# A change to a kernel

A Trainium2 kernel in raw Bass. Each change is traced through the code before it is run; then its result is given, and at the end why.

## The inputs

From the reference program:

~~~python
D_MODEL = 2048
BATCH = 1
SEQ = 256
DEPTH = 1
DEC_BATCH = 8
DEC_SEQ = 1
PAST_LEN = 2048
PAGE_SIZE = 128
HEAD_DIM = 128
H_DN = 8
H_MOBA = 8
W_DN = H_DN * HEAD_DIM
W_MOBA = H_MOBA * HEAD_DIM
W_MIX = W_DN + W_MOBA
CONV_W = 4
CONV_CH = 3 * W_DN
DN_CHUNK = 64
MOBA_BLOCK = 256
MOBA_TOPK = 3
MOBA_Q_CHUNK = 16
N_BUCKETS = 32
MAX_DISTANCE = 128
N_MEM = 256
H_X = 4
W_X = H_X * HEAD_DIM
D_FF = -(-(8 * D_MODEL) // (3 * 256)) * 256
ALPHA = (2 * DEPTH) ** 0.25
BETA_INIT = (8 * DEPTH) ** -0.25
LN_EPS = 1e-5
RMS_EPS = 1e-6
L2_EPS = 1e-6
OFF_ZA = 3 * W_DN
OFF_BA = 4 * W_DN
OFF_AA = OFF_BA + H_DN
OFF_QB = OFF_AA + H_DN
OFF_KB = OFF_QB + W_MOBA
OFF_VB = OFF_KB + W_MOBA
W_IN_COLS = OFF_VB + W_MOBA
kernel_name = 'hybrid_gdn_moba_decoder_step'
~~~

The reference program's inputs, by name, type and shape:

~~~text
x_prompt: float32 [1, 256, 2048]
x_sample: float32 [8, 1, 2048]
cache_k: float32 [1, 160, 128, 8, 128]
cache_v: float32 [1, 160, 128, 8, 128]
cache_mem_k: float32 [1, 8, 256, 4, 128]
cache_mem_v: float32 [1, 8, 256, 4, 128]
state_dn: float32 [1, 8, 8, 128, 128]
state_conv: float32 [1, 8, 3, 3072]
page_table: int32 [8, 16]
mem_prompt: float32 [1, 256, 2048]
w_in: float32 [1, 2048, 7184]
dn_conv_w: float32 [1, 4, 3072]
dn_a_log: float32 [1, 8]
dn_dt_bias: float32 [1, 8]
dn_norm_w: float32 [1, 128]
w_out: float32 [1, 2048, 2048]
rel_bias: float32 [32, 8]
x_wq: float32 [1, 2048, 512]
x_wkv: float32 [1, 2048, 1024]
x_wo: float32 [1, 512, 2048]
ffn_w1: float32 [1, 2048, 11264]
ffn_w2: float32 [1, 5632, 2048]
ln_g: float32 [1, 3, 2048]
ln_b: float32 [1, 3, 2048]
~~~

## The kernel

This version passes the check below. Parts that the changes do not touch are left out, as marked.

~~~python
from contextlib import ExitStack
import math
import numpy as np
import concourse.bass as bass
from concourse import mybir
F32 = mybir.dt.float32
F32R = mybir.dt.float32r
I32 = mybir.dt.int32
U32 = mybir.dt.uint32
ACT = mybir.ActivationFunctionType
ALU = mybir.AluOpType
AXX = mybir.AxisListType.X
ds = bass.ds
P = 128
D_MODEL = 2048
KC = D_MODEL // P
SEQ = 256
NSAMP = 8
T = SEQ + NSAMP
H = 8
HX = 4
N_MEM = 256
PAST = 2048
PAGE = 128
PAGES = PAST // PAGE
BLOCKS = PAST // 256
TOPK = 3
# ... lines 28 to 36 left out
PARTS = 4
K_RING = 8
# ... lines 39 to 45 stand in the diff
    _at += _width
C_COLS = _at
def shape_constants():
    c = np.zeros((P, C_COLS), np.float32)
    def part(name):
# ... lines 51 to 57 stand in the diff
    part("tri")[:] = r[:, None] <= r[None, :]
    part("future")[:] = np.where(r[:, None] <= r[None, :], 0.0, NEG)
    part("ones")[:] = 1.0
# ... lines 61 to 79 left out
class Steps:
    def __init__(self, sem, names, start=0):
        self.sem, self.start = sem, start
# ... lines 83 to 85 left out
    def at(self, name, i=0):
# ... lines 87 to 89 left out
def wait(eng, steps, name, i=0):
    eng.wait_ge(steps.sem, steps.at(name, i))
def build(nc, a, o):
    ctx = ExitStack()
    with ctx:
        def sb(name, shape, dt=F32, stack=ctx):
            return stack.enter_context(nc.sbuf_tensor(name, shape, dt))
        def sem(name):
            return ctx.enter_context(nc.semaphore(name))
# ... lines 99 to 105 stand in the diff
            at, w = _C[name]
            return C[0:rows, at:at + w]
        ident, ones = const("ident"), const("ones")
# ... lines 109 to 118 left out
        qb = sb("qb", [P, H, T], stack=mix)
# ... lines 120 to 137 left out
        picked = sb("picked", [64, TOPK, BLOCKS], stack=mix)
        sraw = sb("sraw", [P, PAST], stack=mix)
        pj_flat = pj[:].rearrange("p a n -> p (a n)")
        x_in = pj_flat[:, 0:KC * T].rearrange("p (k n) -> p k n", k=KC)
        kv_flat = kv[:].rearrange("p a n -> p (a n)")
        at = 0
        def small(width, rows_=P):
# ... lines 145 to 163 left out
        z_flat = pj_flat[:, 24 * T:32 * T]
        qz = z_flat[:, 0:NSAMP * H * 32].rearrange("p (b h n) -> p b h n", b=NSAMP, h=H)
        at_ = 16 * T - 5 * T - 2 * SEQ
# ... lines 167 to 172 left out
        kring_flat = kring[:].rearrange("p r h t -> p (r h t)")
# ... lines 174 to 176 left out
        def two(index):
            at = 9 * 4 * P + index * 2 * P
# ... lines 179 to 182 left out
        def span(room, at, width, rows_=P):
            return room[0:rows_, at:at + width]
        probs = span(z_flat, 0, TOPK * 256 + 1, 64)
        own_diag = span(z_flat, 769, 64, 64)
        pstat = span(z_flat, 833, 3, 64)
# ... lines 188 to 196 stand in the diff
        so = span(C, LEVELS_AT + 576, 64).rearrange("p (h b) -> p h b", h=H)
        pown = span(z_flat, 2048, 64).rearrange("p (b h) -> p b h", b=NSAMP)
# ... lines 199 to 222 stand in the diff
        s_rooms += [[(pj_flat, 14 * T), (pj_flat, 22 * T)]]
        def state_half(b, half):
            room_, at = s_rooms[b][half]
            return span(room_, at, HALF).rearrange("p (h n) -> p h n", h=4)
        u_rows = span(chain, 10 * HALF, 256).rearrange("p (s n) -> p s n", s=2)
        v_rows = span(chain, 10 * HALF + 256, 256).rearrange("p (s n) -> p s n", s=2)
# ... lines 229 to 245 left out
        at = 0
        def room(width, rows_=P):
# ... lines 248 to 273 left out
        M = ctx.enter_context(nc.psum_tensor("M", [P, 6, 512], F32))
# ... lines 275 to 280 left out
        hi_done, raw_used, mm_done, psum_free = (sem(n) for n in ("hi_done", "raw_used", "mm_done", "psum_free"))
# ... lines 282 to 294 left out
        a_nrm = steps("a_nrm", ["q", "k"])
        a_pool = steps("a_pool", ["edge"])
# ... lines 297 to 304 stand in the diff
        b_act = steps("b_act", ["egb", "dec", "kcn", "u0", "s1", "u1", "sq", "oc", "log", "rsq"])
        b_dve = steps("b_dve", ["da", "qd", "at0", "rk", "kd", "qkd", "vb", "ct", "t1_0", "x_0", "y_1"] +
# ... lines 307 to 315 stand in the diff
        c_pe = steps("c_pe", ["tv", "sc", "tp", "oo"])
        c_act = steps("c_act", ["tv", "e", "tp"])
# ... lines 318 to 324 stand in the diff
        g_act = steps("g_act", ["r0", "r1"])
# ... lines 326 to 332 stand in the diff
        h_dve = steps("h_dve", ["g", "k", "s"])
        f_pe = steps("f_pe", ["rms", "read2", "read3"])
        f_act = steps("f_act", ["sq", "log", "rsq", "hi2", "hi3", "hi0", "hi1"])
        f_dve = steps("f_dve", ["ow", "lo2", "oz", "lo3", "lo0", "lo1"])
        k_full = [sem(f"k_full{s}") for s in range(K_RING)]
# ... lines 338 to 362 left out
        STAGES = {}
# ... lines 364 to 368 left out
        UNITS = 4 * (STAGES["a"][1] + STAGES["b"][1])
        KEY_UNITS = 4 * STAGES["a"][1]
# ... lines 371 to 384 left out
        def groups_at(u, end):
            group = 2 * (u - KEY_UNITS - 3) + end - 1
# ... lines 387 to 390 left out
        def load_unit(sp, turn, u, src, nk=KC):
# ... lines 392 to 397 left out
        def lower(eng, turn, u, nk=KC):
# ... lines 399 to 406 left out
        def products(pe, out, s, w_at, x_hi, x_lo, nk, before=lambda k: None, after=lambda k: None, done=None, order=(),
                     read=None, read_at=()):
# ... lines 409 to 421 left out
        def unit(pe, turn, u, x_hi, x_lo, width=T, nk=KC, before=lambda k: None, after=lambda k: None, order=(),
                 read=None, read_at=()):
# ... lines 424 to 427 left out
        def lower_half(eng, turn, u, half):
# ... lines 429 to 432 left out
            ins = eng.tensor_tensor(wl[:, u % 2, part], raw[:, u % 2, part], wh[:, u % 2, part].bitcast(F32), ALU.subtract)
# ... lines 434 to 451 left out
        KTAIL = 56 - 24
# ... lines 453 to 461 left out
        RH = lambda k: rx[:, 0, k, 0:T + 2] if k < FIRST_WIDE else wide_h[:, k - FIRST_WIDE, 0:T + 2]
        RL = lambda k: rx[:, 1, k, 0:T + 2] if k < FIRST_WIDE else wide_l[:, k - FIRST_WIDE, 0:T + 2]
# ... lines 464 to 467 left out
        def settle(eng):
            eng.wait_ge(d_const, 16)
        GROUPS = [("w1a", "w2a", 0, 16), ("w1b", "w2b", 16, 16), ("w1c", "w2c", 32, 12)]
        E_OUT = 16 * 3
        END = STAGES["w2c"][0] + STAGES["w2c"][1]
# ... lines 473 to 491 stand in the diff
            turn, n = STAGES["q"]
            sp.wait_ge(raw_used, 1)
            parts = [slice(per * g, per * (g + 1)) for g in range(PARTS)]
            first, second, third = (w_tile(a["w_in_t"], KTAIL + u) for u in range(3))
            for g, part in enumerate(parts):
                end = g == PARTS - 1
                sp.dma_start(x_in[:, part], a["x_t"][:, part]).then_inc(d_x[g], 16)
                sp.dma_start(raw[:, 0, part], first[:, part]).then_inc(raw_full[0] if end else d_w[g], 16)
# ... lines 500 to 503 left out
            sp.dma_start(C[:, 0:P], a["constants"][:, 0:P]).then_inc(d_eye, 16)
# ... lines 505 to 513 left out
            def load_pages(j, part=range(4)):
                _, pages = nc.values_load_multi_w_load_instructions(
# ... lines 516 to 521 left out
            for u in range(4, 4 * n):
                load_unit(sp, turn + u // 4, u % 4, w_tile(a["w_in_t"], KTAIL + u))
                half = u - 4
# ... lines 525 to 534 left out
            for u in range(KEY_UNITS):
                load_unit(sp, turn, u + 1, mixer_tile(u + 1))
                for j in bursts_at(u):
                    if j >= 2:
                        load_pages(j)
# ... lines 540 to 548 stand in the diff
                        sp.dma_start(state_half(b, s), a["state_dn"][0, b, 4 * s:4 * s + 4].rearrange("h d e -> d h e"))\
                          .then_inc(d_state[b // 4], 16)
# ... lines 551 to 573 stand in the diff
            sp.wait_ge(s_out, 64)
            sp.wait_ge(v_used, 14)
            load_states(4, 7)
            sp.wait_ge(v_used, 15)
            load_states(7, 8)
            ahead(46)
# ... lines 580 to 586 left out
            wait(sp, w_dve, "rows")
# ... lines 588 to 595 left out
            for name in ("wk", "xq", "wv"):
                turn, _ = STAGES[name]
                for u in range(4):
                    load_unit(sp, turn, u, w_tile(a[{"wk": "x_wk_t", "xq": "x_wq_t", "wv": "x_wv_t"}[name]], u))
            turn, _ = STAGES["xo"]
# ... lines 601 to 623 left out
        def _(pool):
# ... lines 625 to 641 left out
            def decays(p):
                if p:
                    wait(pool, b_dve, "ow", p - 1)
                nc.gpsimd.tensor_tensor(tg, over(const("tri")), g_hc[:, 2 * p:2 * p + 2].rearrange("p h c -> p (h c)")
                                        .unsqueeze(2).to_broadcast([P, 4, P]), ALU.mult).then_inc(b_mask.sem, 1)
            def level(p, l):
# ... lines 648 to 653 left out
                mask = C[:, _C["levels"][0] + l * P:_C["levels"][0] + (l + 1) * P]
                nc.gpsimd.tensor_tensor(cm, at0, over(mask), ALU.mult).then_inc(b_mask.sem, 1)
# ... lines 656 to 683 stand in the diff
            nc.gpsimd.memset(zk, 0.0).then_inc(e_pool.sem, 1)
            for s in range(2):
# ... lines 686 to 690 left out
            pool.dma_start(o["conv_kept"], a["state_conv"][0, :, 1:3]).then_inc(conv_kept, 16)
# ... lines 692 to 722 left out
        def _(act):
# ... lines 724 to 832 left out
            def decays(p):
                wait(act, b_dve, "da", p)
                if p:
                    act.wait_ge(s_out, 16 * p)
                nc.scalar.activation(egb, M[:, A_].rearrange("p (h c n) -> p h c n", h=2, c=2)[:, :, 1],
                                     ACT.Exp).then_inc(b_act.sem, 1)
                for w in range(4):
                    ins = nc.scalar.activation(dec[:, w], dec[:, w], ACT.Exp, bias=ngc[:, 2 * p + w // 2, w % 2:w % 2 + 1])
                ins.then_inc(b_act.sem, 1)
# ... lines 842 to 875 left out
            for u in range(UNITS):
# ... lines 877 to 879 left out
                if u == KEY_UNITS:
                    act.wait_ge(k_used, K_RING + NSAMP * PAGES)
                    nc.scalar.copy(sraw[0:64, 0:1024].rearrange("p (g n) -> p g n", g=2), M[0:64, 0:2]).then_inc(se_act.sem, 1)
# ... lines 883 to 887 left out
                elif u == KEY_UNITS + 2:
                    wait(act, n_pe, "sum")
                    nc.scalar.activation(smp_rs.rearrange("p c b -> p (c b)"), M[:, 1, 0:P], ACT.Ln, bias=L2_EPS).then_inc(n_act.sem, 1)
                    wait(act, n_act, "log")
# ... lines 892 to 898 stand in the diff
                    decays(p)
# ... lines 900 to 905 left out
                if u in (UNITS - 4, UNITS - 3):
                    s = u - (UNITS - 4)
                    wait(act, g_dve, "clear")
                    wait(act, g_pe, f"rows{s}")
                    for g in range(2):
                        ins = nc.scalar.copy(u_rows[32 * g:32 * g + 16, s], M[32 * g:32 * g + 16, 2 + s, 0:P])
                    ins.then_inc(g_act.sem, 1)
                if u == KEY_UNITS + 11:
# ... lines 914 to 921 stand in the diff
                    act.preload_act_table_set("natural_log_exp_and_others")
# ... lines 923 to 927 left out
                    wait(act, w_dve, "out")
                    for g in range(2):
                        wait(act, f_pe, f"read{2 + g}")
                        nc.scalar.copy(xh[:, 8 + 4 * g:12 + 4 * g], qb[:, 4 * g:4 * g + 4]).then_inc(f_act.sem, 1)
# ... lines 932 to 963 left out
            def layer_norm(i, before={}, after={}):
# ... lines 965 to 969 left out
                for g, part in enumerate(LN_PARTS):
# ... lines 971 to 973 left out
                    for k in range(part.start, part.stop):
                        ins = nc.scalar.activation(xf[:, k], xf[:, k], ACT.Identity, bias=ln_gb[:, 1, i, k:k + 1],
# ... lines 976 to 995 left out
            def memory_keys(u):
                turn, _ = STAGES["wk"]
                unit_done(act, turn, u)
                nc.scalar.copy(mem_k[:, u], psum_g[:, u % 2, 0:N_MEM]).then_inc(psum_free, 1)
            turn, _ = STAGES["wk"]
# ... lines 1001 to 1014 left out
            for h in range(HX):
                for t in range(2):
                    w = 2 * h + t
                    ins = nc.scalar.activation(xatt_p[:, w * 256:(w + 1) * 256], M[:, h, t * 256:(t + 1) * 256], ACT.Exp,
# ... lines 1019 to 1042 left out
            def raw_upper(chunks):
                for k in chunks:
                    ins = nc.scalar.activation(RH(k)[:, 0:T], xf[:, k], ACT.Copy, scale=ln_gb[:, 0, 1, k:k + 1])
# ... lines 1046 to 1130 left out
        def _(dve):
# ... lines 1132 to 1252 left out
                    vec(nc.vector.tensor_tensor(dec, bank4(A_), over(const("future")), ALU.add))
# ... lines 1254 to 1319 left out
            def pick_blocks():
# ... lines 1321 to 1328 left out
                nc.vector.tensor_copy(best_f, best_i).then_inc(se_dve.sem, 1)
                wait(dve, se_dve, "best_f")
                nc.vector.tensor_tensor(picked[:], best_f[:, 0:TOPK].unsqueeze(2).to_broadcast([64, TOPK, BLOCKS]),
                                        const("iota", 64).unsqueeze(1).to_broadcast([64, TOPK, BLOCKS]),
                                        ALU.is_equal).then_inc(se_dve.sem, 1)
            def pick_pages():
                wait(dve, se_dve, "picked")
                wait(dve, s_act, "ptab")
                for half in range(2):
                    last = nc.vector.tensor_tensor(
                        pick_page[:, :, half], picked[:],
                        ptab[:].rearrange("p (n s) -> p s n", s=2)[:, half:half + 1].to_broadcast([64, TOPK, BLOCKS]), ALU.mult)
                last.then_inc(se_dve.sem, 1)
                wait(dve, se_dve, "pick")
# ... lines 1343 to 1350 stand in the diff
                                               ALU.mult).then_inc(n_dve.sem, 1)
                nc.vector.tensor_tensor(smp[:, 8:16], smp[:, 8:16], smp_rs[:, 8:16], ALU.mult).then_inc(n_dve.sem, 1)
            def own_products():
                dve.wait_ge(psum_free, 4 * turn + KEY_UNITS + 2)
                nc.vector.tensor_tensor(prod.rearrange("p b h -> p h b"), qb[:, :, SEQ:T], kv[:, 0:8, SEQ:T],
                                        ALU.mult).then_inc(e_dve.sem, 1)
            def last_page():
                nc.vector.scalar_tensor_tensor(sraw[0:64, 15 * P:], sraw[0:64, 15 * P:], brow[:, 128:129], brow[:, 0:P],
                                               ALU.subtract, ALU.add).then_inc(e_dve.sem, 1)
                wait(dve, e_dve, "last")
            def gather_blocks(first, last):
                for n_ in range(first, last):
                    block_n = sraw[0:64, 256 * n_:256 * (n_ + 1)]
                    if n_:
                        wait(dve, e_dve, f"c{n_ - 1}")
                    for j in range(TOPK):
                        dst = probs[:, 256 * j:256 * (j + 1)]
                        if n_ == 0:
                            ins = nc.vector.tensor_scalar(dst, block_n, picked[:, j, 0:1], None, ALU.mult)
                        else:
                            ins = nc.vector.scalar_tensor_tensor(dst, block_n, picked[:, j, n_:n_ + 1], dst, ALU.mult, ALU.add)
                    ins.then_inc(e_dve.sem, 1)
            def largest():
                wait(dve, e_pe, "own")
                nc.vector.scalar_tensor_tensor(probs[:, 768:769], M[0:64, 0, 448:449], brow[:, 128:129], brow[:, 129:130],
                                               ALU.subtract, ALU.add).then_inc(e_dve.sem, 1)
                wait(dve, e_dve, "own")
                nc.vector.tensor_reduce(pstat[:, 0:1], probs, AXX, ALU.max, negate=True).then_inc(e_dve.sem, 1)
            def probabilities():
                wait(dve, e_act, "exp")
                nc.vector.reciprocal(pstat[:, 2:3], pstat[:, 1:2]).then_inc(e_dve.sem, 1)
                wait(dve, e_dve, "rsum")
                nc.vector.tensor_scalar(probs, probs, pstat[:, 2:3], None, ALU.mult).then_inc(e_dve.sem, 1)
                wait(dve, e_dve, "norm")
                nc.vector.tensor_scalar(own_diag, ident[0:64, 0:64], probs[:, 768:769], None, ALU.mult).then_inc(e_dve.sem, 1)
            def spread(b):
                if b:
                    dve.wait_ge(v_used, 2 * b)
# ... lines 1389 to 1395 stand in the diff
                nc.vector.tensor_reduce(astat[:, 0, 1:2], M[:, 1, P:3 * P], AXX, ALU.max, negate=True).then_inc(c_dve.sem, 1)
# ... lines 1397 to 1402 left out
            def head_out(j):
                wait(dve, c_pe, "oo", j)
                nc.vector.tensor_copy(qb[:, j, 0:SEQ], M[:, D_, 256:512]).then_inc(c_dve.sem, 1)
            def gated(j):
                wait(dve, z_act, "z", j)
                wait(dve, b_dve, "ow", j // 2)
                nc.vector.tensor_tensor(pj[:, j, 0:SEQ], pj[:, j, 0:SEQ], zt[:, j % 2], ALU.mult).then_inc(z_dve.sem, 1)
# ... lines 1410 to 1432 left out
            def sample_rows(s):
                wait(dve, g_pe, f"rows{s}")
                for g in range(2, 4):
                    ins = nc.vector.tensor_copy(u_rows[32 * g:32 * g + 16, s], M[32 * g:32 * g + 16, 2 + s, 0:P])
                ins.then_inc(g_dve.sem, 1)
# ... lines 1438 to 1441 left out
            def value_rows():
# ... lines 1443 to 1457 stand in the diff
                step = lambda c: delta(p, 4 * r + c) if p >= 0 else None
# ... lines 1459 to 1461 left out
                if u == KEY_UNITS + 3:
# ... lines 1463 to 1475 left out
                if u == KEY_UNITS + 3:
                    spread(0)
                    nc.vector.tensor_copy(pown.rearrange("p b h -> p (b h)"), M[:, 0, 384:448]).then_inc(e_dve.sem, 1)
# ... lines 1479 to 1488 left out
                if u == KEY_UNITS:
                    pick_blocks()
# ... lines 1491 to 1497 stand in the diff
                    gather_blocks(6, BLOCKS)
                    largest()
                elif u == KEY_UNITS + 5:
                    sample_scales()
                    sample_products()
                elif u == KEY_UNITS + 9:
                    dve.wait_ge(psum_free, 4 * turn + FIRST_Z + 2)
                    wait(dve, e_dve, "pown")
                    nc.vector.tensor_tensor(pv, kv[:, 8:16, SEQ:T], pown.rearrange("p b h -> p h b"), ALU.mult).then_inc(e_dve.sem, 1)
                elif u == KEY_UNITS + 10:
                    wait(dve, b_dve, "ow", 3)
                    nc.vector.memset(u_rows, 0.0)
                    nc.vector.memset(v_rows, 0.0).then_inc(g_dve.sem, 1)
# ... lines 1511 to 1551 left out
            def layer_norm(i, between={}):
                at = lambda name: between[name]() if name in between else None
# ... lines 1554 to 1859 left out
        def _(pe):
# ... lines 1861 to 1899 left out
            nc.tensor.matmul(M[:, 2, 0:16], const("tri"), g_hc, start=True, stop=True)
            nc.tensor.matmul(M[:, 2, 16:32], ones, g_hc, start=True, stop=True)
            nc.tensor.matmul(M[:, 2, 32:96], const("ones", 8), gsp.rearrange("p b h -> p (b h)"), start=True, stop=True)
            nc.tensor.matmul(M[:, 2, 96:160], const("ones", 8), bsp.rearrange("p b h -> p (b h)"), start=True,
                             stop=True).then_inc(s_pe.sem, 1)
            unit(pe, turn + 1, 1, XH, XL)
            wait(pe, s_pool, "relr")
            nc.tensor.matmul(M[0:8, 3, 0:OHW], relb, const("onehot_p", 33), start=True, stop=True)
# ... lines 1908 to 1912 left out
            def score(i, u):
# ... lines 1914 to 1916 left out
                pages = [16 * i + 4 * u + p for p in range(4)]
                for m in pages:
                    pe.wait_ge(k_full[m % K_RING], 16 * (m // K_RING + 1))
                for h in range(H):
                    for p, m in enumerate(pages):
                        rows = 32 * p
# ... lines 1923 to 1931 left out
            def delta(p, s):
                def each(out, lhs, rhs, ws=range(4)):
# ... lines 1934 to 1938 left out
                def own(kind, w):
# ... lines 1940 to 2016 left out
                    last = nc.tensor.matmul(out, const("flip"), slope[:, j % 2, P * (1 - t):SEQ], start=False, stop=True)
# ... lines 2018 to 2023 left out
            def head_values(j):
                wait(pe, c_act, "tp", j)
                nc.tensor.matmul(M[:, D_, 256:256 + P], vk_rows[:, 0], att_pt[:, 0], start=True, stop=True)
                nc.tensor.matmul(M[:, D_, 256 + P:512], vk_rows[:, 0], att_pt[:, 1], start=True, stop=False)
                nc.tensor.matmul(M[:, D_, 256 + P:512], vk_rows[:, 1], att_pt[:, 2], start=False, stop=True).then_inc(c_pe.sem, 1)
            def page_values(group):
                b, half = divmod(group, 2)
# ... lines 2031 to 2044 stand in the diff
                if s == 0:
# ... lines 2046 to 2051 left out
                for g in range(4):
                    last = nc.tensor.matmul(M[32 * g:32 * g + 16, 2 + s, 0:P], vz[:, 4 * s + g], ident, start=False, stop=True,
                                            skip_group_check=True)
                last.then_inc(g_pe.sem, 1)
            def beside(u, k):
# ... lines 2057 to 2061 left out
                    head_turn(j - 1)
                elif k == 6 and 0 <= j - 1 < H:
# ... lines 2064 to 2080 stand in the diff
                            last = nc.tensor.transpose(M[:, 1, s * P:(s + 1) * P], v_rows[:, s], ident)
                        last.then_inc(w_pe.sem, 1)
                elif k == 7:
                    for group in groups_at(u, 0):
                        page_values(group)
# ... lines 2086 to 2093 stand in the diff
                    if 0 <= j < H:
                        value_turn(j)
                    if u == KEY_UNITS + 10:
                        wait(pe, g_dve, "kqp")
                        wait(pe, b_act, "rsq", 3)
                        nc.tensor.matmul(M[:, 4, 0:64], ones, dsm[:, 0].rearrange("p b h -> p (b h)"), start=True,
# ... lines 2100 to 2179 left out
            for bh in range(2):
                for h in range(HX):
                    for g in range(4):
                        b = 4 * bh + g
                        at = (b * HX + h) * 32
                        last = nc.tensor.matmul(M[32 * g:32 * g + 32, 4, 0:N_MEM], xqz[:, at:at + 32], xk[:, b, h],
                                                start=(bh == 0 and h == 0), stop=(bh == 1 and h == HX - 1),
                                                skip_group_check=True)
# ... lines 2188 to 2199 left out
            def values(bh):
                pe.wait_ge(xv_full[bh], 16 * 4)
                for h in range(HX):
                    for t in range(2):
                        for g in range(4):
                            b = 4 * bh + g
                            last = nc.tensor.matmul(M[32 * g:32 * g + 8, 4, 0:P], xpz[:, t, b, h], xv(b)[:, t, h],
                                                    start=(bh == 0 and h == 0 and t == 0),
                                                    stop=(bh == 1 and h == HX - 1 and t == 1), skip_group_check=True)
                last.then_inc(x_pe.sem, 1)
# ... lines 2210 to 2271 left out
            for s1_, s2_, first, nk in GROUPS:
# ... lines 2273 to 2280 left out
                def gated_up_to(k):
                    if k in (0, nk - 1):
                        pe.wait_ge(gl_done, first + nk + 1 + (k == nk - 1))
# ... lines 2284 to 2287 left out
                    for u in range(4):
                        unit(pe, i + turn, u, GH, GL, nk=nk)
# ... lines 2290 to 2296 stand in the diff
        ("edge", (P, 24, 3 + NSAMP)), ("conv_kept", (NSAMP, CONV_W - 2, 24 * P))]
def tiles_of(w, width=P):
    rows, cols = w.shape
    return np.ascontiguousarray(w.reshape(rows // P, P, cols // width, width).transpose(2, 1, 0, 3))
def features_first(x):
    return np.ascontiguousarray(x.T.reshape(-1, P, x.shape[0]).transpose(1, 0, 2))
def laid_out(inputs):
# ... lines 2304 to 2316 left out
    w1 = tiles_of(inputs["ffn_w1"][0])
    a["w1_t"] = np.ascontiguousarray(w1.reshape(2, D_FF // P, P, KC, P).transpose(1, 0, 2, 3, 4).reshape(-1, P, KC, P))
    w2 = tiles_of(inputs["ffn_w2"][0])
    for n, first, nk in (("a", 0, 16), ("b", 16, 16), ("c", 32, 12)):
        a["w2%s_t" % n] = np.ascontiguousarray(w2[:, :, first:first + nk])
# ... lines 2322 to 2327 stand in the diff
    return a
def returned(o, inputs):
    y = o["y"].transpose(2, 1, 0).reshape(T, D_MODEL)
    kv = o["kv"].reshape(P, 2, H, T).transpose(1, 3, 2, 0)
    mem = o["mem_k"].transpose(2, 1, 0), o["mem_v"].reshape(P, 2, HX, P).transpose(1, 0, 2, 3).reshape(N_MEM, HX, P)
# ... lines 2333 to 2348 left out
~~~

## The check

Each version is built for the chip and then run in the instruction-level simulator with its race detector on. The run must end, and the outputs must be finite and agree with the reference within bounds. A version can fail by a data race, a semaphore race, a deadlock, NaN or inf, wrong values, a read of memory that it has not written, or a refusal by the build. The simulator fills memory that was never written with NaN and refuses most reads of bytes that still belong to an earlier tile.

## Change 1, to the kernel above

~~~diff
--- before.py
+++ after.py
@@ -39,7 +39,7 @@
 OHW = 384
 _C = {}
 _at = 0
-for _name, _width in (("ident", P), ("flip", P), ("tri", P), ("future", P), ("ones", P), ("eye8", 64), ("eye4", 16),
+for _name, _width in (("ident", P), ("flip", P), ("tri", P), ("future", P), ("ones", P), ("eye8", 64), ("v_row", 32),
                       ("levels", LEVELS * P), ("onehot_p", OHW), ("onehot_s", 130), ("own_row", 64),
                       ("iota", 8)):
     _C[_name] = (_at, _width)
@@ -51,7 +51,7 @@
         a, w = _C[name]
         return c[:, a:a + w]
     part("eye8")[:] = np.eye(8).reshape(1, 64)
-    part("eye4")[:] = np.eye(4).reshape(1, 16)
+    part("v_row")[0:64] = 32 * (np.arange(64) % H)[:, None] + np.arange(32)[None]
     r = np.arange(P)
     part("ident")[:] = np.eye(P)
     part("flip")[:] = np.eye(P)[::-1]
@@ -99,7 +99,6 @@
         def steps(name, names, start=0):
             return Steps(sem(name), names, start)
         gr_scratch = nc.dram_tensor("gr_scratch", (H, OHW), F32).ap()
-        pid_scratch = nc.dram_tensor("pid_scratch", (64, 6), I32).ap()
         u_scratch = nc.dram_tensor("u_scratch", (NSAMP, H, P), F32).ap()
         C = sb("C", [P, C_COLS])
         def const(name, rows=P):
@@ -188,9 +187,9 @@
         prod = span(z_flat, 836, 64).rearrange("p (b h) -> p b h", b=NSAMP)
         smp_rs = span(z_flat, 1408, 128).rearrange("p (c b) -> p c b", b=NSAMP)
         gate, best, best_f, page_f = (span(z_flat, 1536 + 8 * n, 8, 64) for n in range(4))
-        best_i, page_i = span(z_flat, 1568, 8, 64).bitcast(U32), span(z_flat, 1576, 8, 64).bitcast(I32)
+        best_i = span(z_flat, 1568, 8, 64).bitcast(U32)
         pick_page = span(z_flat, 1584, 48, 64).rearrange("p (j s n) -> p j s n", j=TOPK, s=2)
-        pt = span(z_flat, 1024, 384).rearrange("p (t n) -> p t n", t=2 * TOPK)
+        pt_even, pt_odd = (span(z_flat, at_pt, 256) for at_pt in (1024, 1632))
         LEVELS_AT = _C["levels"][0]
         zt = span(C, LEVELS_AT, 512).rearrange("p (s n) -> p s n", s=2)
         zs = span(C, LEVELS_AT + 512, 64).rearrange("p (h b) -> p h b", h=H)
@@ -199,24 +198,25 @@
         pv = conv_w[:].rearrange("p j c -> p (j c)")[:, 0:64].rearrange("p (h b) -> p h b", h=H)
         dsm = sconv[:].rearrange("p c b -> p (c b)").rearrange("p (t b h) -> p t b h", t=3, b=NSAMP)
         f_tmp = sconv[:].rearrange("p c b -> p (c b)").rearrange("p (t h b) -> p t h b", t=3, h=H)
-        V_SLOT = 2 * TOPK * P
-        ATT = 5 * V_SLOT
+        V_SLOT = 4 * P
+        ATT = 7 * V_SLOT
         slope = span(kring_flat, ATT, 512).rearrange("p (s n) -> p s n", s=2)
         att_p = span(kring_flat, ATT + 512, 384)
         att_pt = span(kring_flat, ATT + 896, 384).rearrange("p (w n) -> p w n", w=3)
-        vk_rows = span(kring_flat, ATT + 1280, 256).rearrange("p (w n) -> p w n", w=2)
-        ZP = 2 * TOPK * H * 15
-        zp_flat = span(kring_flat, ATT + 1536, ZP)
-        zp = zp_flat.rearrange("p (t h c) -> p t h c", t=2 * TOPK, h=H)
-        assert ATT + 1536 + ZP <= (K_RING - 2) * H * P
+        vk_rows = span(sraw, 3 * V_SLOT, 256).rearrange("p (w n) -> p w n", w=2)
+        ZP = H // 2 * 3 * 4 * 23
+        zp_flat = span(kring_flat, ATT + 1280, ZP)
+        zp = zp_flat.rearrange("p (r d e c) -> p r d e c", r=H // 2, d=3, e=4)
+        assert ATT + 1280 + ZP <= (K_RING - 2) * H * P
         zk = span(kring_flat, 0, 1024).rearrange("p (b h c) -> p b h c", b=NSAMP, h=H)
         vz = span(C, LEVELS_AT + 640, 128).rearrange("p (b c) -> p b c", b=NSAMP)
         keep = span(C, _C["onehot_s"][0], 128).rearrange("p (t b h) -> p t b h", t=2, b=NSAMP)
-        v_rooms = [(pj_flat, 8 * T), (pj_flat, 8 * T + V_SLOT), (pj_flat, 16 * T), (pj_flat, 16 * T + V_SLOT),
-                   (kring_flat, 0), (kring_flat, V_SLOT), (kring_flat, 2 * V_SLOT), (kring_flat, 3 * V_SLOT),
-                   (kring_flat, 4 * V_SLOT), (sraw, 0), (sraw, V_SLOT), (z_flat, 0)]
-        v_pages = [span(x, at_, V_SLOT).rearrange("p (t n) -> p t n", t=2 * TOPK) for x, at_ in v_rooms]
-        pid_row = C[0:1, _C["onehot_p"][0]:_C["onehot_p"][0] + 384].bitcast(I32)
+        v_rooms = [(pj_flat, (8 + 8 * n) * T + i * V_SLOT) for n in range(2) for i in range(3)]
+        v_rooms += [(kring_flat, i * V_SLOT) for i in range(7)]
+        v_rooms += [(sraw, i * V_SLOT) for i in range(3)] + [(z_flat, i * V_SLOT) for i in range(2)]
+        v_pages = [span(x, at_, V_SLOT) for x, at_ in v_rooms]
+        v_index = span(C, _C["onehot_p"][0], 96).bitcast(U32)
+        wide = span(C, _C["onehot_p"][0] + 96, 192, 64)
         HALF = 4 * P
         s_rooms = [[(chain, b * 2 * HALF), (chain, b * 2 * HALF + HALF)] for b in range(5)]
         s_rooms += [[(kring_flat, b * 2 * HALF), (kring_flat, b * 2 * HALF + HALF)] for b in (1, 2)]
@@ -297,8 +297,8 @@
         n_act, n_pe, n_dve = (steps(f"n_{e}", names) for e, names in (("act", ["sq", "log", "rsq"]), ("pe", ["sum"]),
                                                                     ("dve", ["q", "k"])))
         se_act = steps("se_act", ["rows0"])
-        se_dve = steps("se_dve", ["rows1", "gate", "best", "best_i", "best_f", "picked", "pick", "page_f", "page_i"])
-        d_ptab, d_pid, pid_back = sem("d_ptab"), sem("d_pid"), sem("pid_back")
+        se_dve = steps("se_dve", ["rows1", "gate", "best", "best_i", "best_f", "picked", "pick", "page_f", "wide"])
+        d_ptab = sem("d_ptab")
         lv = range(LEVELS)
         b_pe = steps("b_pe", ["gcb", "kk", "kt", "qk", "vt"] + [f"{n}{l}" for l in lv[1:-1] for n in ("t1_", "xt_")] +
                      [f"{n}{LEVELS - 1}" for n in ("t1_", "yt_", "xt_")] + ["kc", "u0", "s1", "u1", "s2", "o", "rms"])
@@ -307,9 +307,9 @@
                       [n for l in lv[1:-2] for n in (f"t1_{l}", f"x_{l}", f"y_{l + 1}")] +
                       [f"t1_{LEVELS - 2}", f"x_{LEVELS - 2}", f"t1_{LEVELS - 1}", f"y_{LEVELS - 1}", "y_end", "sdec", "sf", "ow"])
         b_mask = steps("b_mask", ["tg"] + [f"cm{l}" for l in lv])
-        e_pe = steps("e_pe", ["own", "pt", "pown"])
+        e_pe = steps("e_pe", ["index", "own", "pt", "pown"])
         e_act = steps("e_act", ["exp", "pt"])
-        e_dve = steps("e_dve", ["prod", "last"] + [f"c{n}" for n in range(BLOCKS)] +
+        e_dve = steps("e_dve", ["prod", "last", "c0", "index"] + [f"c{n}" for n in range(1, BLOCKS)] +
                       ["own", "max", "rsum", "norm", "diag", "pown", "pv"])
         e_pool = steps("e_pool", ["zp", "zk"])
         e_out = sem("e_out")
@@ -318,7 +318,7 @@
         c_dve = steps("c_dve", ["mx", "rc", "pr", "oo"])
         z_act, z_dve = (steps(f"z_{e}", [name]) for e, name in (("act", "z"), ("dve", "oz")))
         slope_in = [sem(f"slope_in{s}") for s in range(2)]
-        v_full = [sem(f"v_full{s}") for s in range(12)]
+        v_full = [sem(f"v_full{s}") for s in range(6)]
         v_used, v_spread = sem("v_used"), sem("v_spread")
         d_state = [sem(f"d_state{s}") for s in range(2)]
         g_pe = steps("g_pe", ["kq", "rows0", "rows1", "turn"])
@@ -326,7 +326,7 @@
         g_dve = steps("g_dve", ["kqp", "clear", "a", "k", "zk", "qk", "gq", "zq", "v0", "v1", "keep", "r0", "r1", "so"])
         w_pe = steps("w_pe", ["turn"])
         w_act = steps("w_act", ["rows"])
-        w_dve = steps("w_dve", ["rows", "out"])
+        w_dve = steps("w_dve", ["rows", "half", "out"])
         u_out = sem("u_out")
         h_in, h_ub = ([sem(f"{n}{s}") for s in range(2)] for n in ("h_in", "h_ub"))
         h_out = [sem(f"h_out{s}") for s in range(2)]
@@ -473,19 +473,16 @@
         def mix_room_free(eng):
             wait(eng, f_dve, "lo1")
             eng.wait_ge(e_out, E_OUT)
-        def load_values(eng, kind, group, heads):
+        def load_values(pool, group):
             b, half = divmod(group, 2)
-            at = (b * H + heads[0]) * 6
-            _, pages = nc.values_load_multi_w_load_instructions(
-                pid_row[:, at:at + 6 * len(heads)], engines={kind}, min_val=0, max_val=a["cache_v"].shape[1] - 1,
-                skip_runtime_bounds_check_because="each value is an entry of the page table")
             if group >= 3:
-                eng.wait_ge(v_used, group - 2)
-            for n_, h in enumerate(heads):
-                s = 4 * (group % 3) + h % 4
-                for t in range(6):
-                    eng.dma_start(v_pages[s][:, t], a["cache_v"][0, ds(pages[6 * n_ + t], 1), :, h].rearrange("a t d -> t (a d)"))\
-                       .then_inc(v_full[s], 16)
+                pool.wait_ge(v_used, group - 2)
+            for q in range(2):
+                for d in range(3):
+                    at = 32 * d + 4 * b + 2 * half + q
+                    pool.indirect_dma_start(v_pages[6 * (group % 3) + 3 * q + d], None, a["cache_v_t"],
+                                            bass.IndirectOffsetOnAxis(ap=v_index[:, at:at + 1], axis=0))\
+                        .then_inc(v_full[2 * (group % 3) + q], 16)
         @block.sync
         def _(sp):
             per = KC // PARTS
@@ -540,9 +537,6 @@
             turn_out, n_out = STAGES["out"]
             def ahead(u):
                 load_unit(sp, turn, u, mixer_tile(u) if u < UNITS else w_tile(a["w_out_t"], u - UNITS))
-            def values(group):
-                half = group % 2
-                load_values(sp, mybir.EngineType.SP, group, (4 * half, 4 * half + 1))
             def load_states(first, last):
                 for b in range(first, last):
                     for s in range(2):
@@ -551,23 +545,8 @@
             ahead(33)
             ahead(34)
             ahead(35)
-            wait(sp, se_dve, "page_i")
-            sp.dma_start(pid_scratch, page_i[:, 0:6]).then_inc(d_pid, 16)
-            sp.wait_ge(d_pid, 16)
-            sp.dma_start(pid_row, pid_scratch.rearrange("r (a n) -> a (r n)", a=1)).then_inc(pid_back, 16)
-            sp.wait_ge(pid_back, 16)
-            values(0)
-            ahead(36)
-            values(1)
-            ahead(37)
-            wait(sp, e_dve, f"c{BLOCKS - 1}")
-            values(2)
-            ahead(38)
-            for group in range(3, 15, 2):
-                values(group)
-                values(group + 1)
-                ahead(39 + (group - 3) // 2)
-            values(15)
+            for u in range(36, 45):
+                ahead(u)
             wait(sp, b_dve, "ow", 3)
             load_states(0, 4)
             ahead(45)
@@ -656,28 +635,30 @@
             def store_state(p):
                 wait(pool, b_dve, "sf", p)
                 pool.dma_start(o["dn_prompt"][0, 0, 2 * p:2 * p + 2].rearrange("h d e -> d h e"), sf).then_inc(s_out, 16)
-            def values(group, heads=(2, 3)):
-                load_values(pool, mybir.EngineType.Pool, group, tuple(4 * (group % 2) + h for h in heads))
+            def values(group):
+                load_values(pool, group)
             for p in range(3):
                 decays(p)
                 keep_edge(2 * p + 2)
                 for l in lv:
                     level(p, l)
                 keep_edge(2 * p + 3)
-                store_state(p)
+                if p < 2:
+                    store_state(p)
+            wait(pool, e_dve, "index")
             pool.wait_ge(k_used, K_RING + NSAMP * PAGES)
+            values(0)
+            store_state(2)
+            nc.gpsimd.memset(pt_even[:, 128:256], 0.0)
+            nc.gpsimd.memset(pt_odd[:, 0:128], 0.0)
             nc.gpsimd.memset(zp_flat, 0.0).then_inc(e_pool.sem, 1)
+            values(1)
+            decays(3)
             pool.wait_ge(psum_free, 4 * turn + KEY_UNITS + 2)
             pool.dma_start(o["kv"][:, 0:8], kv[:, 0:8]).then_inc(e_out, 16)
-            pool.wait_ge(pid_back, 16)
-            values(0)
-            decays(3)
-            values(1)
             wait(pool, e_dve, f"c{BLOCKS - 1}")
-            values(2, (2,))
             wait(pool, e_pe, "pown")
-            values(2, (3,))
-            for group in range(3, 16):
+            for group in range(2, 16):
                 values(group)
             store_state(3)
             pool.wait_ge(v_used, 14)
@@ -892,7 +873,11 @@
                     nc.scalar.activation(smp_rs, smp_rs, ACT.Exp, scale=-0.5).then_inc(n_act.sem, 1)
                 elif u == KEY_UNITS + 3:
                     wait(act, e_pe, "pown")
-                    nc.scalar.copy(pt.rearrange("p t n -> p (t n)"), M[:, 0, 0:384]).then_inc(e_act.sem, 1)
+                    wait(act, e_pool, "zp")
+                    nc.scalar.copy(pt_even[0:64], M[0:64, 0, 0:256])
+                    nc.scalar.copy(pt_even[64:P, 0:128], M[64:P, 0, 0:128])
+                    nc.scalar.copy(pt_odd[64:P], M[64:P, 0, 128:384])
+                    nc.scalar.copy(pt_odd[0:64, 128:256], M[0:64, 0, 256:384]).then_inc(e_act.sem, 1)
                 if 0 <= j - 1 < H:
                     turned(j - 1)
                 if r == 0:
@@ -914,8 +899,8 @@
                     act.wait_ge(v_used, 16)
                     wait(act, g_dve, "clear")
                     for g in range(2):
-                        ins = nc.scalar.copy(v_rows[32 * g:32 * g + 8].rearrange("p s n -> p (s n)"),
-                                             M[32 * g:32 * g + 8, 0, 0:256])
+                        ins = nc.scalar.copy(v_rows[32 * g:32 * g + 16].rearrange("p s n -> p (s n)"),
+                                             M[32 * g:32 * g + 16, 0, 0:256])
                     ins.then_inc(w_act.sem, 1)
                 elif u == UNITS - 1:
                     wait(act, f_pe, "rms")
@@ -1343,8 +1328,10 @@
                 nc.vector.tensor_reduce(page_f[:, 0:6], pick_page.rearrange("p j s n -> p (j s) n"), AXX,
                                         ALU.add).then_inc(se_dve.sem, 1)
                 wait(dve, se_dve, "page_f")
-                nc.vector.memset(page_i[:, 6:8], 0)
-                nc.vector.tensor_copy(page_i[:, 0:6], page_f[:, 0:6]).then_inc(se_dve.sem, 1)
+                nc.vector.scalar_tensor_tensor(wide.rearrange("p (s q) -> p s q", s=6),
+                                               page_f[:, 0:6].unsqueeze(2).to_broadcast([64, 6, 32]), 32.0 * H,
+                                               const("v_row", 64).unsqueeze(1).to_broadcast([64, 6, 32]), ALU.mult,
+                                               ALU.add).then_inc(se_dve.sem, 1)
             def sample_scales():
                 wait(dve, n_act, "rsq")
                 nc.vector.scalar_tensor_tensor(smp[:, 0:8], smp[:, 0:8], SCALE, smp_rs[:, 0:8], ALU.mult,
@@ -1389,7 +1376,10 @@
                 else:
                     wait(dve, e_pool, "zp")
                     wait(dve, e_act, "pt")
-                nc.vector.tensor_copy(zp[:, :, :, 7], pt[:, :, b * H:(b + 1) * H]).then_inc(v_spread, 1)
+                for d, room_, column in ((0, pt_even, 7), (1, pt_odd, 15)):
+                    ins = nc.vector.tensor_copy(zp[:, :, d:d + 2, :, column].rearrange("p r d e -> p r (d e)"),
+                                                room_.rearrange("p (x b r) -> p r x b", b=NSAMP, r=H // 2)[:, :, :, b])
+                ins.then_inc(v_spread, 1)
             def scores_max(j):
                 wait(dve, c_pe, "sc", j)
                 nc.vector.tensor_reduce(astat[:, 0, 0:1], M[:, 1, 0:P], AXX, ALU.max, negate=True)
@@ -1443,15 +1433,19 @@
                 dve.wait_ge(v_used, 16)
                 wait(dve, g_dve, "clear")
                 for g in range(2, 4):
-                    ins = nc.vector.tensor_copy(v_rows[32 * g:32 * g + 8].rearrange("p s n -> p (s n)"),
-                                                M[32 * g:32 * g + 8, 0, 0:256])
+                    ins = nc.vector.tensor_copy(v_rows[32 * g:32 * g + 16].rearrange("p s n -> p (s n)"),
+                                                M[32 * g:32 * g + 16, 0, 0:256])
                 ins.then_inc(w_dve.sem, 1)
             def value_out():
                 wait(dve, w_pe, "turn")
                 wait(dve, e_dve, "pv")
-                nc.vector.tensor_tensor(qb[:, :, SEQ:T].rearrange("p (s g) b -> p s g b", s=2),
-                                        M[:, 1, 0:256].rearrange("p (s g r) -> p s g r", s=2, g=4)[:, :, :, 0:8],
-                                        pv.rearrange("p (s g) b -> p s g b", s=2), ALU.add).then_inc(w_dve.sem, 1)
+                parts = M[:, 1, 0:256].rearrange("p (r x c) -> p r x c", x=2, c=32)
+                pairs = pv.rearrange("p (r c) b -> p r (c b)", c=2)
+                nc.vector.tensor_tensor(pairs, parts[:, :, 0, 0:16], pairs, ALU.add).then_inc(w_dve.sem, 1)
+                wait(dve, w_dve, "half")
+                nc.vector.tensor_tensor(qb[:, :, SEQ:T].rearrange("p (r c) b -> p r c b", c=2),
+                                        parts[:, :, 1, 0:16].rearrange("p r (c b) -> p r c b", c=2),
+                                        pv.rearrange("p (r c) b -> p r c b", c=2), ALU.add).then_inc(w_dve.sem, 1)
             for u in range(UNITS):
                 p, r = pair_at(u)
                 j = u - FIRST_HEAD
@@ -1491,7 +1485,10 @@
                     pick_pages()
                     own_products()
                     last_page()
-                    gather_blocks(0, 3)
+                    gather_blocks(0, 1)
+                    wait(dve, e_pe, "index")
+                    nc.vector.tensor_copy(v_index, M[:, 0, 0:96]).then_inc(e_dve.sem, 1)
+                    gather_blocks(1, 3)
                 elif u == KEY_UNITS + 1:
                     gather_blocks(3, 6)
                 elif u == KEY_UNITS + 2:
@@ -2031,14 +2028,18 @@
                 pe.wait_ge(v_spread, b + 1)
                 if group == 0:
                     wait(pe, e_dve, "pown")
-                for g in range(4):
-                    pe.wait_ge(v_full[4 * (group % 3) + g], 96 * (group // 3 + 1))
+                for q in range(2):
+                    pe.wait_ge(v_full[2 * (group % 3) + q], 48 * (group // 3 + 1))
                 for t in range(6):
-                    for g in range(4):
-                        last = nc.tensor.matmul(M[32 * g:32 * g + 8, 0, half * P:(half + 1) * P],
-                                                zp[:, t, 4 * half + g, 7 - b:15 - b], v_pages[4 * (group % 3) + g][:, t],
-                                                start=(group == 0 and t == 0), stop=(group == 15 and t == 5),
-                                                skip_group_check=True)
+                    d, later = divmod(t, 2)
+                    for q in range(2):
+                        for x in range(2):
+                            rows, e_ = 32 * (2 * q + x), 2 * later + x
+                            last = nc.tensor.matmul(M[rows:rows + 16, 0, half * P:(half + 1) * P],
+                                                    zp[:, 2 * half + q, d, e_, 7 - b:23 - b],
+                                                    v_pages[6 * (group % 3) + 3 * q + d][:, e_ * P:(e_ + 1) * P],
+                                                    start=(group == 0 and t == 0), stop=(group == 15 and t == 5),
+                                                    skip_group_check=True)
                 last.then_inc(v_used, 1)
             def state_rows(s):
                 pe.wait_ge(d_state[s], 16 * 8)
@@ -2064,17 +2065,23 @@
                     head_values(j - 1)
                 if k == 1:
                     if u == KEY_UNITS + 1:
-                        wait(pe, e_dve, "prod")
                         wait(pe, se_act, "rows0")
-                        wait(pe, se_dve, "rows1")
-                        nc.tensor.matmul(M[0:64, 0, 448:449], prod.rearrange("p b h -> p (b h)"), ones[:, 0:1], start=True,
-                                         stop=True).then_inc(e_pe.sem, 1)
+                        wait(pe, se_dve, "wide")
+                        even, odd_ = ident[0:64, 0:64:2], ident[0:64, 1:64:2]
+                        nc.tensor.matmul(M[:, 0, 0:32], wide[:, 0:128], even, start=True, stop=True)
+                        nc.tensor.matmul(M[0:64, 0, 32:64], wide[:, 128:192], even, start=True, stop=True)
+                        nc.tensor.matmul(M[64:P, 0, 32:64], wide[:, 0:64], odd_, start=True, stop=True)
+                        nc.tensor.matmul(M[:, 0, 64:96], wide[:, 64:192], odd_, start=True, stop=True).then_inc(e_pe.sem, 1)
                     elif u == KEY_UNITS + 2:
                         wait(pe, n_act, "sq")
                         nc.tensor.matmul(M[:, 1, 0:P], ones, smp_rs.rearrange("p c b -> p (c b)"), start=True,
                                          stop=True).then_inc(n_pe.sem, 1)
                 elif k == 5:
-                    if u == UNITS - 4:
+                    if u == KEY_UNITS + 1:
+                        wait(pe, e_dve, "index")
+                        nc.tensor.matmul(M[0:64, 0, 448:449], prod.rearrange("p b h -> p (b h)"), ones[:, 0:1], start=True,
+                                         stop=True).then_inc(e_pe.sem, 1)
+                    elif u == UNITS - 4:
                         wait(pe, w_act, "rows")
                         wait(pe, w_dve, "rows")
                         for s in range(2):
@@ -2086,8 +2093,13 @@
                 elif k == 9:
                     if u == KEY_UNITS + 3:
                         wait(pe, e_dve, "norm")
-                        for t in range(6):
-                            last = nc.tensor.transpose(M[:, 0, t * 64:(t + 1) * 64], probs[:, t * P:(t + 1) * P], ident[0:64, 0:64])
+                        even, odd_ = ident[0:64, 0:64:2], ident[0:64, 1:64:2]
+                        for e_ in range(4):
+                            for rows, col0, first, heads_ in ((slice(0, P), 0, 0, even), (slice(0, 64), 128, 512, even),
+                                                              (slice(64, P), 128, 0, odd_), (slice(0, P), 256, 256, odd_)):
+                                width = 4 * (rows.stop - rows.start)
+                                last = nc.tensor.matmul(M[rows, 0, col0 + 32 * e_:col0 + 32 * e_ + 32],
+                                                        probs[:, first + e_:first + width:4], heads_, start=True, stop=True)
                         last.then_inc(e_pe.sem, 1)
                         wait(pe, e_dve, "diag")
                         nc.tensor.matmul(M[:, 0, 384:448], const("ones", 64), own_diag, start=True, stop=True).then_inc(e_pe.sem, 1)
@@ -2290,7 +2302,7 @@
             gathered(2, [acc[:]], [acc2[:]])
             last_sum(2, turn, 16, [xf[:, 15]])
             last_square(2, [xt[:, 1]])
-_PLAIN = ["cache_v", "state_dn", "state_conv", "page_table", "dn_a_log",
+_PLAIN = ["state_dn", "state_conv", "page_table", "dn_a_log",
           "dn_dt_bias", "dn_norm_w", "rel_bias"]
 _OUT = [("y", (P, KC, T)), ("kv", (P, 2 * H, T)), ("mem_k", (P, HX, N_MEM)), ("mem_v", (P, 2, HX * P)),
         ("dn_prompt", (1, 1, H, P, P)), ("dn_sample", (1, NSAMP, H, P, P)),
@@ -2322,6 +2334,7 @@
     a["conv_w_t"], a["ln_g_t"], a["ln_b_t"], a["state_conv_t"] = (
         np.ascontiguousarray(inputs[n][0].reshape(-1, P).T) for n in ("dn_conv_w", "ln_g", "ln_b", "state_conv"))
     a["cache_k_t"] = np.ascontiguousarray(inputs["cache_k"][0].transpose(0, 3, 2, 1).reshape(-1, P, H * PAGE))
+    a["cache_v_t"] = np.ascontiguousarray(inputs["cache_v"][0].transpose(0, 2, 1, 3)).reshape(-1, 4 * P)
     a["page_turns"] = np.ascontiguousarray(inputs["page_table"].reshape(2, 4, 2, PAGES // 2).transpose(1, 3, 2, 0)
                                            .reshape(-1, 4))
     a["constants"] = shape_constants()
~~~

### Trace

1. Hunks in order.
 - `eye4` (16) becomes `v_row` (32) in C.
 - `pid_scratch` goes.
 - `page_i` goes; `pt` splits into `pt_even` and `pt_odd` (z_flat 1024 and 1632).
 - `V_SLOT` 768 to 512, `ATT` 3840 to 3584, `vk_rows` moves to sraw, `zp` is reshaped to 4x3x4x23, 18 value rooms, `v_index` and `wide` in the `onehot_p` columns.
 - Steps: `se_dve` ends in "wide", `e_pe` gains "index", `e_dve` gains "index" after "c0", `v_full` 12 to 6, `w_dve` gains "half".
 - `load_values` becomes three indirect DMAs per q, from Pool only; sync loses its value loads.
 - Pool reordered; ACT makes four pt copies; DVE makes `wide`, `v_index`, a new spread and a two-step `value_out`.
 - PE: index products at k 1, own at k 5, new pt products, 16-row page values.
 - `cache_v_t` replaces `cache_v` on the host.

2. Index arithmetic. `cache_v_t` puts head before token and folds 4 tokens into a row of 512, so page g, head h, row q is 256g + 32h + q. `wide` is `page_f * 32.0 * H` plus `v_row`, with v_row = 32(row % 8) + q: equal. It is made from SBUF operands on 64 partitions starting at 0. Columns are 32s + q for s = 0..5, 192 in all.

3. Index products. `wide[:, 0:128]` with `ident[0:64, 0:64:2]` puts pages 0..3 of even row 2c on the 128 partitions of column c. Columns 32:64 get even pages 4,5 on partitions 0:64 and odd pages 0,1 on 64:128. Columns 64:96 get odd pages 2..5. All 128x96 values are written before `tensor_copy(v_index, M[:, 0, 0:96])`. Pool's `32 * d + 4 * b + 2 * half + q` is c = 4b + r with r = 2half + q: right. The middle trip b=3, half=1, q=0, d=1 gives column 46, inside the mixed tile. The largest is 64+28+2+1 = 95.

4. Are bank 0 and the index buffers free? PE waits "rows0" (ACT's last read of M[0:64, 0:2]) and "wide", which comes after "rows1" on the same semaphore. DVE waits "index" before its copy, and the own product waits `e_dve` "index" before it writes bank 0 again, so no two engines meet there. `wide` takes columns 96..288 of a 384-wide `onehot_p`, whose PE product precedes all scores. That is closed by the score chain.

5. Counts. DVE issues prod, last, c0, index, c1, c2, matching the new `e_dve` list. `gather_blocks(1, 3)` waits "c0" first. PE issues index, own, pt, pown, matching `e_pe`.

6. Can the new DVE wait deadlock? In block KEY_UNITS, DVE waits for PE at unit KEY_UNITS+1, k 1. The previous code had PE wait "prod" at that same place, and "prod" precedes the new wait, as does "wide". The remaining question is whether DVE lowers that unit's weights before this block; those lines are left out, so it stays a residual risk.

7. Can Pool deadlock? It now waits `e_dve` "index" before `store_state(2)` and `decays(3)`. Formerly `decays(3)` followed psum_free 4*turn+KEY_UNITS+2 and the page-id round trip, so pair 3 already could not begin until near the same unit. If the pair's first PE step sits at KEY_UNITS+1 before k 1, a cycle would appear; `pair_at` is left out. Also residual.

8. pt products. Partition m = 32s + q and e mean token 4m + e of the gathered probabilities, which is `probs[:, first + e_:first + width:4]`: 128 or 64 columns, ending at 512 or 768 of 769. The four pieces match the index tiles. ACT copies even d 0,1 and odd d 1,2; the two quarters it skips are pt_even[64:, 128:256] and pt_odd[0:64, 0:128]. Pool's memsets cover both, and ACT waits "zp" before overwriting the other parts.

9. Were those z_flat bytes in use? `qz` spans 0..2048, and Pool waits for all of `k_used` before its memsets. `pick_page` ends at 1632, where `pt_odd` begins, and that ends at 1888, below `pown` at 2048. No overlap.

10. Spread and window. Even heads go to column 7 of d 0,1 and odd heads to column 15 of d 1,2. Window 7-b:23-b puts them at outputs b and 8+b: b=0 takes 7..22, b=7 takes 0..15. The remaining columns are zero from the memset. (d e) merges because 4x23 = 92 is the d step. The read pattern `(x b r)` has x=8, b=8, r=4, which is 256.

11. Accumulation. For q, x the rows are 32(2q+x), one quadrant each. Group 0, t 0 starts each quadrant, clearing its bits over the bank as the Trainium skill's PSUM page states; group 1's first write to columns 128:256 then overwrites. `pown` has been read by then through the wait on `e_dve` "pown".

12. Rooms. Group%3 = 0 takes pj 8T..8T+1536 and 16T..16T+1536, the old extents. Group%3 = 1 takes kring 0..3072; group%3 = 2 takes kring 3072..3584, sraw 0..1536 and z 0..1024. The z part now covers own_diag, pstat and prod, but group 2 waits "pown", after PE's reads of probs, prod and own_diag. ZP is 1104; 3584+1280+1104 = 5968, within 6144. After v_used 14, states take kring 1024..3072, which group 14 does not use.

13. `vk_rows` at sraw 1536..1792 is score block 6. Could ACT write it early? `value_turn` stands in the k 9 arm behind the KEY_UNITS+3 wait for "norm", which follows all gathers. FIRST_HEAD's value is left out, but bank 1 carries the scale sum at KEY_UNITS+2, so heads starting earlier look unlikely.

14. DMA counts. Three loads of 16 give 48 per group and q; PE waits 48(group//3+1): 48 at group 0, 144 at group 7, 288 at group 15. Reuse waits `v_used` group-2, so two groups never share a count. The DMA skill wants the full count, and it is waited for.

15. `value_out`. Transposed columns are (s, q, x, 32) = (r x c), and rows 8c+b match `(c b)`. The first add writes back into pv exactly in place; "half" is awaited before the second. Each add has one PSUM input.

16. Forecast: values, rooms and counts agree. The riskiest new access is the index copy in bank 0, closed by PE's wait on `e_dve` "index" before the own product. Some chance of deadlock remains from steps 6 and 7. A pass is expected.

Verdict before the run: it passes the check (chance of passing: 76 in 100).

### Result

The version passed the check. It also gave the right result on a Trainium2 chip.

## Why change 1 passed

A near version failed with a data race:

~~~text
RaceCondition: Serialization hazard (Pool instruction with Q7 core 4 writing SBUF partitions 64-79 then Pool instruction with Q7 core 0 writing SBUF partitions 64-79): the earlier instruction is Pool instruction #43 and engine Pool is only synchronized with Pool instructions through #42 when the current instruction issues; two Q7 cores both reading, or both writing, the same 16 SBUF partitions at the same time can corrupt data and hang the Pool engine (seen on trn2 hardware). Make the Pool engine wait for the earlier instruction's completion before it issues the current one.
Earlier instruction:
[cut]
~~~

From that version to this one:

~~~diff
--- before.py
+++ after.py
@@ -650,6 +650,6 @@
             values(0)
             store_state(2)
-            nc.gpsimd.memset(pt_even[64:P, 128:256], 0.0)
-            nc.gpsimd.memset(pt_odd[0:64, 0:128], 0.0)
+            nc.gpsimd.memset(pt_even[:, 128:256], 0.0)
+            nc.gpsimd.memset(pt_odd[:, 0:128], 0.0)
             nc.gpsimd.memset(zp_flat, 0.0).then_inc(e_pool.sem, 1)
             values(1)
~~~

The easiest place to break was Pool's clearing of the quarters that ACT does not copy. `nc.gpsimd.memset(pt_even[:, 128:256], 0.0)` starts at partition 0, so Q7 core k clears partitions 16k to 16k+15. The printed full-height Pool work around it, such as the `cm` product in `level` and `memset(zp_flat, 0.0)`, uses the same map, so each core only follows itself there.

In the near version `pt_even[64:P, 128:256]` starts at 64. Cores count from the operand's start, so core 0 writes partitions 64-79, which core 4 writes in a full-height instruction. The message names exactly that: core 4 first, core 0 second, with Pool synchronized only through #42. The second is the `pt_even` memset; the first is likely the preceding full-height Pool instruction, which may be a `level` product or stand in left-out lines.

The rule comes from the message; the Trainium skill's GPSIMD page adds that consecutive Pool instructions are no barrier between cores. Clearing all rows costs nothing: ACT waits on `e_pool` "zp" before it writes `pt_even[0:64]` and `pt_odd[64:P]`. Values agree by the `v_index` layout and the 48-per-group counts.

The trace in hindsight. The forecast was right. One phrase in step 8 is false: it has the slices of `probs` end at 512 or 768, but the third piece has `first` 0 and `width` 256, so the four end at 512, 768, 256 and 768. The layout that step 8 argues for still holds. Steps 3, 10 and 14 carry the values and the counts, and their numbers recount.

Step 8 came to the deciding lines but closed them with "Pool's memsets cover both", a test of coverage only; which Q7 core writes which partitions was not asked. Step 16 named the bank 0 copy as riskiest instead.

Steps 6 and 7 left deadlock open on left-out lines; the run settles both, for it ended. Step 4's "closed by the score chain" and step 13's place for FIRST_HEAD also rested on left-out lines; the pass bears them out.

To carry over. When a Pool memset or product is added beside full-height Pool work, check its start partition: an operand starting at 64 gives partitions 64-79 to core 0, where a full-height one gives them to core 4, and without a wait the two can collide.
